# A change to a kernel

A Trainium2 kernel in raw Bass. Each change is traced through the code before it is run; then its result is given, and at the end why.

## The inputs

From the reference program:

~~~python
D_MODEL = 1024
BATCH = 1
SEQ = 256
DEPTH = 2
CHUNK = 128
N_SGU_GROUPS = 8
SGU_WIDTH = D_MODEL
SGU_GROUP = SGU_WIDTH // N_SGU_GROUPS
DIFF_HEAD_DIM = 64
N_DIFF_HEADS = D_MODEL // (2 * DIFF_HEAD_DIM)
DIFF_QK_WIDTH = N_DIFF_HEADS * 2 * DIFF_HEAD_DIM
DIFF_V_WIDTH = N_DIFF_HEADS * 2 * DIFF_HEAD_DIM
Q_BLOCK = 128
ROPE_THETA = 10000.0
N_BRANCH = 2
IN_WIDTH = 2 * SGU_WIDTH + 2 * DIFF_QK_WIDTH + DIFF_V_WIDTH + N_BRANCH * D_MODEL
SPLITS = [SGU_WIDTH, 2 * SGU_WIDTH, 2 * SGU_WIDTH + DIFF_QK_WIDTH,
          2 * SGU_WIDTH + 2 * DIFF_QK_WIDTH,
          2 * SGU_WIDTH + 2 * DIFF_QK_WIDTH + DIFF_V_WIDTH]
D_FF = 2816
ALPHA = (2.0 * DEPTH) ** 0.25
BETA = (8.0 * DEPTH) ** -0.25
LN_EPS = 1e-5
CHUNK_2 = 64
HEAD_DIM = 64
NORM_EPS = 1e-6
D_RWKV = D_MODEL // 2
N_RWKV_HEADS = D_RWKV // HEAD_DIM
D_CONV = D_MODEL // 2
CONV_WIDTH = 31
LORA_DECAY = 64
LORA_ICLR = 64
LORA_GATE = 128
GN_EPS = 1e-5 * HEAD_DIM
CONV_LN_EPS = 1e-5
N_C_LAYERS = DEPTH // 2
def setup_inputs(seed=0):
    out = dict(first_inputs(seed))
    for name, value in second_inputs(seed + 1).items():
        if name != "x":
            out[name + "_2"] = value
    return out
def setup_inputs(seed=0):
    import zlib
    import numpy as np
    out = dict(_drawn_inputs(seed))
    spreads = {}
    factors = {'gate_b': 8.0,
     'sgu_ln_g': 8.0,
     'sgu_ln_b': 8.0,
     'sgu_b': 8.0,
     'diff_ln_g': 8.0,
     'a_lnx_g_2': 4.812,
     'a_lnx_b_2': 3.525,
     'b_ln_g_2': 3.396,
     'b_ln_b_2': 3.613,
     'c_q_norm_g_2': 7.673,
     'c_k_norm_g_2': 8.0}
    for name, (base, spread) in spreads.items():
        noise = np.random.default_rng([zlib.crc32(name.encode()), seed]).standard_normal(out[name].shape)
        drawn = base * np.exp(spread * noise) if base else spread * noise
        out[name] = __import__('jax').numpy.asarray(drawn.astype(out[name].dtype))
    for name, factor in factors.items():
        out[name] = (out[name] * factor).astype(out[name].dtype)
    return out
~~~

## The kernel

This version passes the check below. Parts that the changes do not touch are left out, as marked.

~~~python
import math
from contextlib import ExitStack, contextmanager
import numpy as np
import concourse.bass as bass
import concourse.mybir as mybir
P = 128
T = 256
TB = T // P
D = 1024
KT = D // P
FF = 2816
STEP = 256
STEPS = FF // STEP
DEPTH = 2
HALF = 512
SLOTS = 6
UNIT = 2048
LN_EPS = 1e-5
RMS_EPS = 1e-6
ALPHA = (2.0 * DEPTH) ** 0.25
GROUPS = 8
DHEADS = 8
HD = 64
ROPE_THETA = 10000.0
NEG = -1e30
IN1 = 7168
COL_U, COL_Q, COL_V, COL_G = 0, 2048, 4096, 5120
RH = 8
LORA = 256
RW = 512
# ... lines 31 to 36 stand in the diff
DIFF_GENS = (11, 7)
class Counts:
    def __init__(self, engine, held):
        self.engine, self.held, self.loops = engine, held, []
        self.seen = {n: 1 for n in STARTED}
    def so_far(self, name):
        v = self.seen.get(name, 0)
        for i, per_pass in self.loops:
            if per_pass.get(name, 0):
                v = i * per_pass[name] + v
        return v
    def count(self, name, k=1):
        self.seen[name] = self.seen.get(name, 0) + k
    def next(self, name, k=1):
        self.count(name, k)
        return self.so_far(name)
    def hold(self):
        self.engine.sem_inc(self.held, 1)
    @contextmanager
    def loop(self, n, which):
        per_pass = PER_PASS.get(which, {})
        before = dict(self.seen)
        self.hold()
        with self.engine.Fori(0, n) as i:
            self.loops.append((i, per_pass))
            yield i
            self.loops.pop()
        grew = {k: v - before.get(k, 0) for k, v in self.seen.items() if v != before.get(k, 0)}
        assert grew == per_pass, (which, grew)
        for k, v in grew.items():
            self.seen[k] = before.get(k, 0) + n * v
PER_PASS = {
    "sp ffn": {"lo0": 1, "lo1": 1, "lo2": 1},
    "act ffn": {"ld0": 32, "used0": 1, "ld1": 32, "used1": 1, "ht_tr": 1, "ld2": 16, "used2": 1},
    "dve ffn": {"hi0": 1, "used0": 1, "lo0": 1, "hi1": 1, "used1": 1, "lo1": 1, "h_silu": 2, "ht_hi": 1, "hi2": 1, "used2": 1,
        "lo2": 1},
    "pe ffn": {"lo0": 1, "lo1": 1, "h_ready": 1, "ht_ready": 1, "lo2": 1},
}
USED = ("x", "w_in", "gate_b", "sgu_ln_g", "sgu_ln_b", "sgu_w", "sgu_b", "lam", "diff_ln_g", "w_branch", "w_out",
        "ffn_w1", "ffn_w3", "ffn_w2", "ln_g", "ln_b",
        "norm_gains_2", "ffn_w_gate_2", "ffn_w_up_2", "ffn_w_down_2", "a_w_in_2", "a_shift_mu_2",
        "a_decay_up_2", "a_decay_base_2", "a_iclr_up_2", "a_iclr_base_2", "a_gate_up_2", "a_k_k_2", "a_k_a_2",
        "a_r_k_2", "a_lnx_g_2", "a_lnx_b_2", "b_conv_w_2", "b_conv_b_2", "b_ln_g_2", "b_ln_b_2", "ab_w_out_2",
        "c_w_in_2", "c_forget_bias_2", "c_q_norm_g_2", "c_k_norm_g_2", "c_w_out_2")
def program(nc, a, out):
    f32, f32r, bf16 = mybir.dt.float32, mybir.dt.float32r, mybir.dt.bfloat16
    ACT = mybir.ActivationFunctionType
    ALU = mybir.AluOpType
    X = mybir.AxisListType.X
    ds = bass.ds
    ctx = ExitStack()
    ctx.enter_context(nc.allow_non_contiguous_dma("small parameters"))
# ... lines 89 to 94 left out
    wh = [sb(f"wh{s}", [P, UNIT], f32r)[:, :] for s in range(4)]
# ... lines 96 to 103 left out
    hTh = [sb("hTh", [P, 2, T], f32r)]
    hTl = [sb("hTl", [P, 2, T], f32r)]
# ... lines 106 to 117 left out
    bank = [ctx.enter_context(nc.psum_tensor(f"bank{i}", [P, HALF], f32)) for i in range(8)]
    def part(at, *shape):
        n = int(np.prod(shape))
# ... lines 121 to 131 left out
    for s, (f_at, h_at, l_at) in enumerate(((4096, 6144, 8192), (0, 10240, 12288)), 4):
        wf.append(part(f_at, UNIT))
        wh.append(over(f"wh{s}", h_at, UNIT)[:, :])
        wl.append(over(f"wl{s}", l_at, UNIT)[:, :])
    hTh.append(over("hTh1", 2048, 2, T))
    hTl.append(over("hTl1", 2560, 2, T))
# ... lines 138 to 166 left out
    negm_wide, identb = negm_f.bitcast(bf16), identb_f.bitcast(bf16)
    negm = negm_wide[:, P:T]
# ... lines 169 to 171 left out
    new("held", "start_ld", "const_ld", "warm", "zeros", "first_hi", "first_lo", "half", "pre_var", "pre_rstd")
# ... lines 173 to 181 left out
    new("sq", "x_new", "done", "head_var", "head_rstd", "c_ld", "sel_ready", "fsq", "fabs", "fln", "cumT_ready", "eT1_tr", "eT1_ready")
# ... lines 183 to 188 left out
    SEM = {n: ctx.enter_context(nc.semaphore(n)) for n in names}
# ... lines 190 to 212 left out
    k_grams = [part(at, 4, 2, P) for at in (0, 1024, 4096, 5120)]
    b_grams = [part(at, 4, P) for at in (10240, 10752, 8192, 8704)]
    w_s = part(13312, TB, RW)
    u_s = part(2048, TB, RW)
    y_rwkv = part(6144, TB, RW)
    y_conv = part(7168, TB, RW)
    y_sq = part(9216, TB, RW)
    yflat = y[:, :, :].rearrange("p b n -> p (b n)")
    def two(t):
        return t.rearrange("p (b n) -> p b n", b=TB)
    lora_q, lora_p, lora_m = (two(yflat[:, j * 512:(j + 1) * 512]) for j in range(3))
    loraT = yflat[:, 1536:2048].rearrange("p (w t) -> p w t", w=2)
    gluT = yflat[:, 0:4 * (CONV - 1 + T)].rearrange("p (c t) -> p c t", c=4)
    conv_g = yflat[:, 1152:1152 + RW]
    lora_up = hid[:, :, :].rearrange("p b n -> p (b n)")
    gate_up = sil[:, :, :].rearrange("p b n -> p (b n)")
    lnx_g, lnx_b = lora_up, gate_up
    k_k, k_a = (nc.alloc_sbuf_tensor_at(f"row{j}", [P, RW], f32, offset=hT_at + 4 * RW * j)[:, :] for j in range(2))
    mu_v, r_k = k_k, k_a
    gflat = gains[:, :, :].rearrange("p a n -> p (a n)")
    pair_t, pair_m = gflat[:, 0:P], gflat[:, P:2 * P]
    merge_m = [pair_m] + [gflat[:, (2 + m) * P:(3 + m) * P] for m in range(6)]
    gram_m = gflat[:, 8 * P:10 * P].rearrange("p (w t) -> p w t", w=2)
    cum_in, cum_ex = gflat[:, 10 * P:11 * P], gflat[:, 11 * P:12 * P]
    tot_m = gflat[:, 12 * P:12 * P + 2]
    h_sum, h_rstd, bonus = (gflat[:, 1544 + 16 * j:1560 + 16 * j] for j in range(3))
    tot_s = gflat[:, 1592:1596]
    state = k_k.rearrange("p (q n) -> p q n", q=4)
    N_t, D_t, DT_t, Z_t = ([wf[s][:, g * HALF:(g + 1) * HALF].rearrange("p (a t) -> p a t", a=4) for g in range(4)]
                           for s in (0, 3, 2, 1))
    rows_T = [nc.alloc_sbuf_tensor_at(f"rows_T{b}", [P, 4, 4, P], f32, offset=xT_at + 4 * KT * T * b) for b in range(TB)]
    ROW_A, ROW_R, ROW_B, ROW_K = range(4)
    start_bank, first_dt, z_bank, fill_bank = (1, 3, 4, 5), (6, 7, 4, 5), (1, 3), (0, 2)
    FILLS = [(kind, 4 * b + n if kind == "key" else 2 * b + n) for b in range(TB) for kind, count in (("beta", 2), ("key", 4))
             for n in range(count)]
    def merge_group(i):
        return 2 * (i // 12) + i % 2
    def merge_level(i):
        return i % 12 // 2 + 1
    def heads(t):
        return t.rearrange("p (h n) -> p h n", n=HD)
    def per_head(t):
        return t.rearrange("p (h a) -> p h a", a=1).broadcast_to([P, RH, HD])
    def both(t):
        return t.rearrange("p (a n) -> p a n", a=1).broadcast_to([P, TB, t.shape[1]])
    def four(t):
        return t.rearrange("p (a n) -> p a n", a=1).broadcast_to([P, 4, P])
    fqkT = part(0, 2, 8, T)
    fval = part(4096, TB, D)
    fgate = part(6144, TB, D)
    fsq_k = [fgate[:, b, HALF:D] for b in range(TB)]
    sel = part(12288, FOX, P)
# ... lines 265 to 271 stand in the diff
    fabs = hid.rearrange("p b n -> p (b n)")[0:FOX, 0:T]
# ... lines 273 to 279 stand in the diff
        c = Counts(sp, SEM["held"])
        def load(s, *pieces):
            sp.wait_ge(SEM[f"lo{s}"], c.so_far(f"lo{s}"))
            c.count(f"lo{s}")
            for dst, src in pieces:
                sp.dma_start(dst, src).then_inc(SEM[f"ld{s}"], 16)
        def rows(w):
            return w.rearrange("(k p) n -> p k n", p=P)
        def up_unit(w1, w3, j, s, h):
            dst = wf[s].rearrange("p (k n) -> p k n", k=4)
            load(s, *((dst[:, :, m * STEP:(m + 1) * STEP],
                       rows(w)[:, 4 * h:4 * h + 4, ds(j * STEP, STEP)]) for m, w in enumerate((w1, w3))))
        def up(w1, w3, j, s):
            for h in range(2):
                up_unit(w1, w3, j, s + h, h)
        def down(w2, j, s=2):
            load(s, (wf[s].rearrange("p (k n) -> p k n", k=2), rows(w2[ds(j * STEP, STEP), :])))
        def half_panel(w, col, s, h):
            load(s, (wf[s].rearrange("p (k n) -> p k n", k=4), rows(w)[:, 4 * h:4 * h + 4, ds(col, HALF)]))
        def panel(w, col, pair):
            for h in range(2):
                half_panel(w, col, 2 * pair + h, h)
        def ffn(w1, w3, w2, led=False, next_led=False, first=False):
            if not led:
                up(w1, w3, 0, 4)
            if not next_led:
                up(w1, w3, 1, 0)
            down(w2, 0)
            if first:
                constants_in()
            down(w2, STEPS - 1, 3)
            with c.loop(STEPS - 2, "sp ffn") as j:
                up(w1, w3, j + 2, 0)
                down(w2, j + 1)
        def constants_in():
            for dst, src in ((mhalf[:, :], a["c_mhalf"]), (cs, a["c_rope"]), (tri, a["c_tri"]), (laminit, a["c_laminit"]),
                             (negm_f, a["c_negm"]), (identb_f, a["c_identb"])):
                sp.dma_start(dst, src).then_inc(SEM["const_ld"], 16)
        sp.dma_start(ident[:, :], a["c_ident"]).then_inc(SEM["start_ld"], 16)
        sp.dma_start(x[:, :, :], a["x"][0].rearrange("(b p) n -> p b n", p=P)).then_inc(SEM["start_ld"], 16)
        for n in STARTED:
            sp.sem_inc(SEM[n], 1)
        for l in range(DEPTH):
            w1, w3, w2 = (a[n][l] for n in ("ffn_w1", "ffn_w3", "ffn_w2"))
            w_in, w_br, w_out = (a[n][l] for n in ("w_in", "w_branch", "w_out"))
            ffn(w1[0], w3[0], w2[0], first=l == 0)
            for n, pair in enumerate((2, 0, 1, 0, 1, 0, 1, 0, 1, 0, 1, 0, 1)):
                panel(w_in, n * HALF, pair)
            panel(w_br[0], 0, 0)
            panel(w_in, 13 * HALF, 1)
            panel(w_br[0], HALF, 1)
            for p in range(2):
# ... lines 332 to 364 left out
        load(4, (wf[4][:, 0:KT * FOX].rearrange("p (k n) -> p k n", k=KT), rows(wc)[:, :, 4 * D:4 * D + FOX]))
        for col, pair in ((HALF, 0), (D + HALF, 1), (2 * D + HALF, 0), (3 * D, 0), (3 * D + HALF, 1)):
            panel(wc, col, pair)
# ... lines 368 to 376 left out
    def _(pool):
# ... lines 378 to 425 left out
        copy = pool.tensor_copy
# ... lines 427 to 450 left out
        def shift(dst, src, got):
            pool.wait_ge(SEM["q_ready"], c.next("q_ready"))
            pool.dma_start(dst[1:P, :, :], src[0:P - 1, :, :]).then_inc(SEM[got], 16)
            pool.dma_start(dst[0:1, 1, :], src[P - 1:P, 0, :]).then_inc(SEM[got], 16)
        shift(lora_p, lora_q, "prev0_ld")
        for dst, src in ((gate_up, a["a_gate_up_2"][0]), (k_a, bcast_row(a["a_k_a_2"], RW)),
                         (iclr_base, bcast_row(a["a_iclr_base_2"], RW))):
            pool.dma_start(dst, src).then_inc(SEM["ab_ld"], 16)
        shift(kp, kq, "prev1_ld")
        for dst, src in ((convw_rows[0:31, :], a["b_conv_w_2"][0]), (convw_rows[31:32, :], a["b_conv_b_2"]),
                         (mu_r, bcast_row(mu[0:1, 0:RW], RW))):
            pool.dma_start(dst, src).then_inc(SEM["ab_ld"], 16)
        pool.wait_ge(SEM["kk_ready"], c.next("kk_ready"))
        pool.dma_start(mu_v, bcast_row(mu[0:1, 2 * RW:3 * RW], RW)).then_inc(SEM["late_ld"], 16)
        power(h_rstd, h_sum, 16, "head_var", "head_rstd")
        pool.wait_ge(SEM["k_new"], c.next("k_new"))
        pool.wait_ge(SEM["g_ready"], c.next("g_ready", TB))
        for dst, src in ((r_k, bcast_row(a["a_r_k_2"].rearrange("o h n -> o (h n)"), RW)),
                         (conv_g, bcast_row(a["b_ln_g_2"], RW)), (conv_b, bcast_row(a["b_ln_b_2"], RW)),
                         (lnx_g, bcast_row(a["a_lnx_g_2"], RW)), (lnx_b, bcast_row(a["a_lnx_b_2"], RW))):
            pool.dma_start(dst, src).then_inc(SEM["late_ld"], 16)
        shift(kp, kq, "prev0_ld")
        def product(dst, s0, s1, op=ALU.mult):
            pool.tensor_tensor(dst, s0, s1, op).then_inc(SEM["made"], 1)
            pool.wait_ge(SEM["made"], c.next("made"))
        shift(kp, kq, "prev1_ld")
        pool.wait_ge(SEM["late_ld"], c.next("late_ld", 16 * 6))
        pool.wait_ge(SEM["rk_ready"], c.next("rk_ready"))
        product(r_t, r_t, k_new)
        pool.tensor_tensor(r_t, r_t, both(r_k), ALU.mult).then_inc(SEM["rk_made"], 1)
        pool.wait_ge(SEM["bonus_done"], c.next("bonus_done"))
        for b in range(TB):
            product(heads(r_t[:, b, :]), heads(rv_t[:, b, :]), per_head(bonus[:, 8 * b:8 * b + 8]))
        product(r_t, r_t, both(lnx_b), ALU.add)
        product(r_t, r_t, g_t)
        pool.tensor_tensor(g_t, g_t, both(lnx_g), ALU.mult).then_inc(SEM["post_made"], 1)
        power(h_rstd[:, 0:8], h_sum[:, 0:8], 8, "head_var", "head_rstd")
        for b in range(TB):
            norm(b)
        power(h_rstd[:, 8:16], h_sum[:, 8:16], 8, "head_var", "head_rstd")
        pool.wait_ge(SEM["ya_ready"], c.next("ya_ready", TB))
        two_norms(0, 3, 0, 4)
        two_norms(0, 5, 1, 0)
        loads = [(fbias, a["c_forget_bias_2"].rearrange("o d -> d o")), (ones_c, a["c_ones"][0:FOX, 0:1])]
        for w, n in enumerate(("c_q_norm_g_2", "c_k_norm_g_2")):
            for m in range(2):
                loads.append((qk_gain[m * HD:(m + 1) * HD, w:w + 1], a[n].rearrange("o d -> d o")))
        for dst, src in loads:
            pool.dma_start(dst, src).then_inc(SEM["c_ld"], 16)
        two_norms(1, 1, 1, 2)
        def head_norms():
# ... lines 502 to 512 stand in the diff
        gains_load(g2[1, 5:6, :], g2[1, 5:6, :])
        for b in range(TB):
            norm(b)
    @block.scalar
    def _(act):
        c = Counts(act, SEM["held"])
        def prep(s, dmas=1):
            act.wait_ge(SEM[f"ld{s}"], c.next(f"ld{s}", 16 * dmas))
            act.wait_ge(SEM[f"used{s}"], c.so_far(f"used{s}"))
            c.count(f"used{s}")
            act.activation(wh[s], wf[s], ACT.Copy).then_inc(SEM[f"hi{s}"], 1)
        def take_x(b, banks=(6, 7)):
            for r in range(2):
                act.wait_ge(SEM["tr"], c.next("tr"))
                act.activation(xTh[:, 4 * r:4 * r + 4, b * P:(b + 1) * P],
                               bank[banks[r]][:, :].rearrange("p (k t) -> p k t", k=4), ACT.Copy).then_inc(SEM["xt_hi"], 1)
        def silu(b, bk):
            act.activation(sil[:, b, :], bank[bk][:, 0:STEP], ACT.Silu).then_inc(SEM["h_silu"], 1)
        def first_up(b, bk):
            act.wait_ge(SEM["up"], c.next("up"))
            silu(b, bk)
        def take_hidden(b, i):
            act.wait_ge(SEM["ht_tr"], c.next("ht_tr"))
            act.activation(hTh[i][:, :, b * P:(b + 1) * P],
                           bank[6][:, :].rearrange("p (k t) -> p k t", k=2)[:, :, b * P:(b + 1) * P], ACT.Copy)\
               .then_inc(SEM["ht_hi"], 1)
        def square_sum(b):
            if b == 0:
                act.wait_ge(SEM["half"], c.next("half"))
            else:
                act.wait_ge(SEM["used3"], c.so_far("used3"))
            for h in range(2):
                act.activation(y[:, b, h * HALF:(h + 1) * HALF], bank[2 * b + h][:, :], ACT.Square,
                               accum_out=ssq[:, 2 * b + h:2 * b + h + 1]).then_inc(SEM["sq"], 1)
        def new_square_sum(b):
            act.wait_ge(SEM["x_new"], c.next("x_new"))
            act.activation(y[:, b, :], x[:, b, :], ACT.Square, accum_out=ssq[:, 2 * b:2 * b + 1]).then_inc(SEM["sq"], 1)
        LN, RMS, LN_RMS = (False, False), (True, True), (False, True)
        def skewed_head(before):
            if before[0]:
                square_sum(1)
            prep(1, 2)
            prep(2)
            if before[1]:
                new_square_sum(1)
            first_up(0, 4)
            take_hidden(0, 1)
            first_up(0, 5)
            take_x(1)
            take_hidden(0, 0)
            act.wait_ge(SEM["used5"], c.so_far("used5"))
# ... lines 564 to 571 left out
        def take_both(i):
            act.wait_ge(SEM["ht_tr"], c.next("ht_tr"))
            act.activation(hTh[i][:, :, :], bank[6][:, :].rearrange("p (k t) -> p k t", k=2), ACT.Copy)               .then_inc(SEM["ht_hi"], 1)
        def first_head():
# ... lines 576 to 581 left out
            act.activation(wh[4][:, 0:half], wf[4][:, 0:half], ACT.Copy).then_inc(SEM["first_hi"], 1)
            act.activation(wh[4][:, half:UNIT], wf[4][:, half:UNIT], ACT.Copy).then_inc(SEM["hi4"], 1)
# ... lines 584 to 599 left out
        def ffn(before, after):
# ... lines 601 to 605 left out
            with c.loop(STEPS - 3, "act ffn"):
# ... lines 607 to 612 left out
                act.activation(hTh[0][:, :, :], bank[6][:, :].rearrange("p (k t) -> p k t", k=2), ACT.Copy)\
# ... lines 614 to 659 left out
        def preps(pair):
            prep(2 * pair)
            prep(2 * pair + 1)
# ... lines 663 to 868 left out
        def norm_in(s, at, half, squares=fsq):
# ... lines 870 to 876 left out
        def take_heads(w, half, banks=(6, 7)):
            for b in range(TB):
                act.wait_ge(SEM["rope_tr"], c.next("rope_tr"))
                act.activation(fqkT[:, w, 4 * half:4 * half + 4, b * P:(b + 1) * P],
# ... lines 881 to 907 left out
        act.activation(wh[4][:, 0:KT * FOX], wf[4][:, 0:KT * FOX], ACT.Copy).then_inc(SEM["hi4"], 1)
# ... lines 909 to 965 left out
    def _(dve):
        c = Counts(dve, SEM["held"])
        def low(s):
# ... lines 969 to 971 left out
            dve.tensor_tensor(wl[s], wf[s], wh[s].bitcast(f32), ALU.subtract).then_inc(SEM[f"lo{s}"], 1)
        def lows(pair):
            low(2 * pair)
            low(2 * pair + 1)
        def settle(ins):
            ins.then_inc(SEM["dve"], 1)
            dve.wait_ge(SEM["dve"], c.next("dve"))
# ... lines 979 to 987 left out
        def take_hidden(b, i):
            dve.wait_ge(SEM["ht_hi"], c.next("ht_hi"))
            at = slice(b * P, (b + 1) * P)
            dve.tensor_tensor(hTl[i][:, :, at], bank[6][:, :].rearrange("p (k t) -> p k t", k=2)[:, :, at],
                              hTh[i][:, :, at].bitcast(f32), ALU.subtract).then_inc(SEM["ht_ready"], 1)
# ... lines 993 to 997 left out
        def moments(src, b):
            for h in range(2):
                ins = dve.bn_stats(stats[:, h, :], src[:, b, h * HALF:(h + 1) * HALF])
            settle(ins)
            c.hold()
            settle(dve.bn_aggr(mv[:, b, :], stats[:, :, :].rearrange("p a b -> p (a b)")))
            dve.tensor_scalar(ve[:, b:b + 1], mv[:, b, 1:2], LN_EPS, None, ALU.add).then_inc(SEM["var"], 1)
        def normalise(dst, src, gb, b, to):
            settle(dve.scalar_tensor_tensor(src[:, b, :], src[:, b, :], mv[:, b, 0:1], gb[:, 0, :], ALU.subtract, ALU.mult))
# ... lines 1007 to 1020 left out
        class LayerNorm:
            def __init__(self, then_rms=False):
                self.then_rms, self.last, self.to_rms = then_rms, False, then_rms
            def variance(self, b):
# ... lines 1025 to 1028 left out
                settle(ins)
# ... lines 1030 to 1039 left out
        class RmsNorm:
            def __init__(self, factor, last=False):
                self.factor, self.last, self.to_rms = factor, last, not last
            def variance(self, b):
# ... lines 1044 to 1046 left out
                settle(dve.tensor_tensor(ssq[:, 2 * b:2 * b + 1], ssq[:, 2 * b:2 * b + 1], ssq[:, 2 * b + 1:2 * b + 2], ALU.add))
                dve.tensor_scalar(ve[:, b:b + 1], ssq[:, 2 * b:2 * b + 1], 1.0 / (D * self.factor ** 2),
                                  RMS_EPS / self.factor ** 2, ALU.mult, ALU.add).then_inc(SEM["var"], 1)
            def scaled(self, b):
# ... lines 1051 to 1056 left out
                settle(ins)
# ... lines 1058 to 1064 left out
        def take_both(i):
            dve.wait_ge(SEM["ht_hi"], c.next("ht_hi"))
            dve.tensor_tensor(hTl[i][:, :, :], bank[6][:, :].rearrange("p (k t) -> p k t", k=2),
                              hTh[i][:, :, :].bitcast(f32), ALU.subtract).then_inc(SEM["ht_ready"], 1)
        def first_head(half):
# ... lines 1070 to 1072 left out
            dve.tensor_tensor(wl[4][:, 0:cols], wf[4][:, 0:cols], wh[4][:, 0:cols].bitcast(f32), ALU.subtract)\
# ... lines 1074 to 1077 left out
            dve.tensor_tensor(wl[4][:, cols:UNIT], wf[4][:, cols:UNIT], wh[4][:, cols:UNIT].bitcast(f32), ALU.subtract)\
# ... lines 1079 to 1117 left out
        def ffn(before, after, half, first=False):
# ... lines 1119 to 1123 left out
            with c.loop(STEPS - 3, "dve ffn"):
# ... lines 1125 to 1130 left out
                dve.tensor_tensor(hTl[0][:, :, :], bank[6][:, :].rearrange("p (k t) -> p k t", k=2),
                                  hTh[0][:, :, :].bitcast(f32), ALU.subtract).then_inc(SEM["ht_ready"], 1)
# ... lines 1133 to 1164 left out
        dve.memset(sil[:, 0, 0:P], 0.0).then_inc(SEM["zeros"], 1)
        for l in range(DEPTH):
# ... lines 1167 to 1186 left out
            settle(dve.tensor_tensor(lam4[:, :, 0, :], lam4[:, :, 0, :], lam4[:, :, 1, :], ALU.mult))
            dve.tensor_reduce(lam_c[:, 0:2], lam4[:, :, 0, :], X, ALU.add).then_inc(SEM["lam_s"], 1)
            for n in range(4):
                p, at = n % 2, 1 - n % 2
                dve.wait_ge(SEM[f"used{2 * at + 1}"], c.so_far(f"used{2 * at + 1}"))
                for b in range(TB):
                    src = bank[2 * b + at][:, :].rearrange("p (h m d) -> p h m d", m=2, d=HD // 2)
                    r2 = rope2.rearrange("p (h m d) -> p h m d", m=2, d=HD // 2)
                    cos = cs[:, 0:1, b, :].broadcast_to([P, 8, HD])
# ... lines 1196 to 1198 left out
                    for m in range(2):
                        ins = dve.tensor_tensor(r2[:, :, m, :], src[:, :, 1 - m, :],
                                                sin[:, :, m, :].broadcast_to([P, 8, HD // 2]), ALU.mult)
# ... lines 1202 to 1204 left out
                    else:
                        settle(ins)
# ... lines 1207 to 1210 left out
            settle(dve.tensor_tensor(lam_c[:, 2:3], lam_c[:, 1:2], lam_c[:, 0:1], ALU.subtract))
            settle(dve.tensor_tensor(lam_c[:, 2:3], lam_c[:, 2:3], laminit[:, l, 0:1], ALU.subtract))
            for r in range(2):
                dve.wait_ge(SEM["sgw_tr"], c.next("sgw_tr"))
                dve.tensor_tensor(sgu_wT[:, 4 * r:4 * r + 4, :], bank[4 + r][:, :].rearrange("p (g t) -> p g t", g=4),
                                  tri[:, :].rearrange("p (a t) -> p a t", a=1).broadcast_to([P, 4, P]), ALU.mult)\
# ... lines 1217 to 1237 left out
            def combine():
                dve.wait_ge(SEM["e_ready"], c.next("e_ready", 4))
                settle(dve.reciprocal(att[:, 8:12], att[:, 4:8]))
                settle(dve.tensor_scalar(att[:, 9:12:2], att[:, 9:12:2], lam_c[:, 2:3], None, ALU.mult))
                dve.tensor_scalar(e_t[:, 1, 0:P], e_t[:, 1, 0:P], att[:, 9:10], None, ALU.mult)
                settle(dve.tensor_scalar(e_t[:, 1, P:P + T], e_t[:, 1, P:P + T], att[:, 11:12], None, ALU.mult))
# ... lines 1244 to 1272 left out
            settle(dve.tensor_scalar(orstd, orstd, laminit[:, l, 1:2], None, ALU.mult))
            dve.wait_ge(SEM["o_out"], c.next("o_out", 8))
            yh = y[:, :, :].rearrange("p b (h e) -> p (b h) e", e=P)
            def heads_out(b):
                hs = slice(8 * b, 8 * b + 8)
                settle(dve.tensor_tensor(yh[:, hs, :], yh[:, hs, :],
                                         orstd[:, hs].rearrange("p (h a) -> p h a", a=1).broadcast_to([P, 8, P]), ALU.mult))
                dve.tensor_tensor(yh[:, hs, :], yh[:, hs, :], dgain.rearrange("p (a e) -> p a e", a=1).broadcast_to([P, 8, P]),
                                  ALU.mult).then_inc(SEM["hb_ready"], 1)
            def gate_out(br, p, b):
# ... lines 1283 to 1291 left out
                else:
                    settle(ins)
# ... lines 1294 to 1336 left out
        def unmixed(dst, mu, at, s=None):
# ... lines 1338 to 1355 left out
        settle(mixed_in(k_new, kp, "prev1_ld"))
# ... lines 1357 to 1360 left out
        settle(dve.tensor_reduce(h_sum, kq.rearrange("p b (h n) -> p (b h) n", n=HD), X, ALU.add))
# ... lines 1362 to 1372 left out
        settle(dve.tensor_tensor(kk_h, kk_h, h_rstd.rearrange("p (h a) -> p h a", a=1).broadcast_to([P, 16, HD]), ALU.mult))
# ... lines 1374 to 1384 left out
        settle(dve.scalar_tensor_tensor(kq, beta, -1.0, both(k_a), ALU.add, ALU.mult))
# ... lines 1386 to 1390 left out
        settle(dve.scalar_tensor_tensor(beta, beta, -1.0, kappa, ALU.mult, ALU.mult))
# ... lines 1392 to 1397 left out
        settle(mixed_in(r_t, kp, "prev0_ld"))
# ... lines 1399 to 1431 left out
        def take_gram(f):
# ... lines 1433 to 1435 left out
            if kind == "key":
                dve.tensor_tensor(k_grams[n // 2][:, 2 * (n % 2):2 * (n % 2) + 2, :, :],
                                  o.rearrange("p (a w t) -> p a w t", a=2, w=2),
                                  gram_m.rearrange("p (a w) t -> p a w t", a=1).broadcast_to([P, 2, 2, P]), ALU.mult)\
# ... lines 1440 to 1443 left out
        def centred(b):
            dve.wait_ge(SEM["y_mm"], c.next("y_mm"))
            s, o = h_sum[:, 8 * b:8 * b + 8], bank[2 + b][:, :]
            settle(dve.tensor_reduce(s, heads(o), X, ALU.add))
            settle(dve.tensor_scalar(s, s, -1.0 / HD, None, ALU.mult))
            dve.tensor_tensor(heads(y_rwkv[:, b, :]), heads(o), per_head(s), ALU.add).then_inc(SEM["yc_ready"], 1)
        def first_state():
# ... lines 1451 to 1454 left out
            for o in range(2):
                f = slice(o * HD, (o + 1) * HD)
                ins = dve.scalar_tensor_tensor(state[f, :, f], bank[0][f, 0:256].rearrange("p (q n) -> p q n", q=4),
                                               1.0 / small_scale, tot_s[f, :].rearrange("p (q a) -> p q a", a=1).broadcast_to([HD, 4, HD]),
# ... lines 1459 to 1489 left out
        def spread(b):
            dve.wait_ge(SEM["yc_sq"], c.next("yc_sq"))
            s = h_sum[:, 8 * b:8 * b + 8]
            settle(dve.tensor_reduce(s, heads(y_sq[:, b, :]), X, ALU.add))
            dve.tensor_scalar(s, s, 1.0 / HD, GN_EPS, ALU.mult, ALU.add).then_inc(SEM["head_var"], 1)
        def gated_y(b):
            t = y_rwkv[:, b, :]
            dve.wait_ge(SEM["head_rstd"], c.next("head_rstd"))
            settle(dve.tensor_tensor(heads(t), heads(t), per_head(h_rstd[:, 8 * b:8 * b + 8]), ALU.mult))
            settle(dve.tensor_tensor(t, t, g_t[:, b, :], ALU.mult))
            dve.tensor_tensor(t, t, r_t[:, b, :], ALU.add).then_inc(SEM["ya_ready"], 1)
        def conv_stats(b):
            settle(dve.bn_stats(stats[:, 0, :], bank[6 + b][:, :]))
            c.hold()
            settle(dve.bn_aggr(mv[:, b, :], stats[:, 0, :]))
            dve.tensor_scalar(ve[:, b:b + 1], mv[:, b, 1:2], LN_EPS, None, ALU.add).then_inc(SEM["var"], 1)
            settle(dve.scalar_tensor_tensor(y_conv[:, b, :], bank[6 + b][:, :], mv[:, b, 0:1], conv_g, ALU.subtract, ALU.mult))
# ... lines 1507 to 1540 left out
        def head_squares(squares=fsq):
            for b in range(TB):
                dve.wait_ge(SEM["fsq"], c.next("fsq"))
                settle(dve.tensor_reduce(fss[:, b, :], squares[b].rearrange("p (h d) -> p h d", d=HD), X, ALU.add))
                dve.tensor_scalar(fss[:, b, :], fss[:, b, :], 1.0 / HD, RMS_EPS, ALU.mult, ALU.add).then_inc(SEM["head_var"], 1)
        def scale_heads(half):
            for b in range(TB):
                dve.wait_ge(SEM["head_rstd"], c.next("head_rstd"))
                t = y[:, b, half * HALF:(half + 1) * HALF].rearrange("p (h d) -> p h d", d=HD)
                dve.tensor_tensor(t, t, frs[:, b, :].rearrange("p (h a) -> p h a", a=1).broadcast_to([P, 8, HD]), ALU.mult)\
                   .then_inc(SEM["rope"], 1)
        def norm_heads(half):
            head_squares()
            scale_heads(half)
        def half_x(b, r, bk):
            dve.wait_ge(SEM["xt_hi"], c.next("xt_hi"))
            at = slice(4 * r, 4 * r + 4), slice(b * P, (b + 1) * P)
            dve.tensor_tensor(xTl[:, at[0], at[1]], bank[bk][:, :].rearrange("p (k t) -> p k t", k=4),
                              xTh[:, at[0], at[1]].bitcast(f32), ALU.subtract).then_inc(SEM["xt_ready"], 1)
        def maxima(h):
            q = h % 2
            dve.wait_ge(SEM[f"s_ready{q}"], c.next(f"s_ready{q}"))
            for j in range(4):
                at = slice(0, P) if j < 2 else slice(P, P + T)
                ins = dve.tensor_reduce(fatt[q][:, j:j + 1], bank[score_banks[q][j % 2]][:, at], X, ALU.max, negate=True)
            ins.then_inc(SEM["smax"], 1)
        def inverses(h):
            dve.wait_ge(SEM["e_ready"], c.next("e_ready", 4))
            settle(dve.reciprocal(fatt[h % 2][:, 8:12], fatt[h % 2][:, 4:8]))
        def take_turned():
            dve.wait_ge(SEM["eT1_tr"], c.next("eT1_tr"))
            dve.tensor_copy(feT[:, 1, :, :], bank[7][:, 0:384].rearrange("p (k t) -> p k t", k=3)).then_inc(SEM["eT1_ready"], 1)
        def take_output(h):
            dve.wait_ge(SEM["o_ready"], c.next("o_ready"))
            dve.tensor_tensor(y[:, :, h * P:(h + 1) * P].rearrange("p b (m e) -> p b m e", m=2),
                              bank[6][:, 0:T].rearrange("p (b m e) -> p b m e", b=TB, m=2),
                              fatt[h % 2][:, 8:12].rearrange("p (b m a) -> p b m a", b=TB, a=1).broadcast_to([P, TB, 2, HD]),
                              ALU.mult).then_inc(SEM["o_out"], 1)
            c.count("o_out")
        def gate_outputs(half):
            dve.wait_ge(SEM["gen0"], c.next("gen0"))
            dve.wait_ge(SEM["o_out"], c.so_far("o_out"))
            at = slice(half * HALF, (half + 1) * HALF)
            for b in range(TB):
                dve.tensor_tensor(y[:, b, at], y[:, b, at], fgate[:, b, at], ALU.mult).then_inc(SEM["hb_ready"], 1)
        head_squares()
        c.count("gen1")
        dve.wait_ge(SEM["hi4"], c.next("hi4"))
        c.count("used4")
        at = slice(0, KT * FOX)
        dve.tensor_tensor(wl[4][:, at], wf[4][:, at], wh[4][:, at].bitcast(f32), ALU.subtract).then_inc(SEM["lo4"], 1)
        scale_heads(0)
        head_squares(fsq_k)
        scale_heads(1)
        c.count("gen0")
        dve.wait_ge(SEM["c_ld"], c.next("c_ld", 16 * 7))
        settle(dve.tensor_scalar(qk_gain[:, 0:1], qk_gain[:, 0:1], HD ** -0.5, None, ALU.mult))
        dve.wait_ge(SEM["used4"], c.so_far("used4"))
        dve.tensor_scalar(flog, bank[1][0:FOX, 0:T], fbias, None, ALU.add).then_inc(SEM["gen1"], 1)
        dve.wait_ge(SEM["gen1"], c.next("gen1"))
        dve.scalar_tensor_tensor(fabs, flog, -1.0, flog, ALU.mult, ALU.max).then_inc(SEM["fabs"], 1)
        lows(0)
# ... lines 1603 to 1608 stand in the diff
        c.count("gen0")
        lows(1)
        maxima(0)
        low(0)
        inverses(0)
        c.count("gen0")
        norm_heads(1)
        maxima(1)
        take_turned()
        low(1)
        inverses(1)
        take_output(0)
        maxima(2)
        take_turned()
        low(2)
        inverses(2)
        take_output(1)
        c.count("gen0")
        norm_heads(1)
        maxima(3)
        take_turned()
        low(3)
        low(0)
        inverses(3)
        take_output(2)
        c.count("gen0")
        maxima(4)
        take_turned()
        low(1)
        inverses(4)
        take_output(3)
        maxima(5)
        take_turned()
        low(0)
        inverses(5)
        take_output(4)
        maxima(6)
        take_turned()
        gate_outputs(0)
        low(1)
        inverses(6)
        take_output(5)
        maxima(7)
        take_turned()
        low(2)
        inverses(7)
        take_output(6)
        half_x(0, 0, 4)
        half_x(1, 0, 5)
        take_turned()
        take_output(7)
        gate_outputs(1)
# ... lines 1661 to 1676 left out
    def _(pe):
# ... lines 1678 to 1682 left out
        def tile(s, k, q, b, o):
            r = slice(q * HALF, (q + 1) * HALF)
            t = slice(b * P, (b + 1) * P)
            return three(o, xTh[:, k, t], xTl[:, k, t], wh[s][:, r], wl[s][:, r], k == 0, k == KT - 1)
        def unit(s, h, b, o, tiles=(0, 1, 2, 3)):
# ... lines 1688 to 1700 left out
        def free(at, taken=True):
# ... lines 1702 to 1706 left out
        def panel(pair, at):
            free(at)
            for h in range(2):
                whole_unit(2 * pair + h, h, outs(at))
# ... lines 1711 to 1726 left out
        def down(s, i, b, ks, first=False, last=False):
            t = slice(b * P, (b + 1) * P)
            for k in ks:
                for n in range(2):
                    r = slice(k * D + n * HALF, k * D + (n + 1) * HALF)
                    ins = three(bank[2 * b + n][:, :], hTh[i][:, k, t], hTl[i][:, k, t], wh[s][:, r], wl[s][:, r],
# ... lines 1733 to 1863 left out
        pe.wait_ge(SEM["zeros"], c.next("zeros"))
        busy(12, 0, sil[:, 0, 0:P])
        pe.wait_ge(SEM["start_ld"], c.next("start_ld", 16 * 2))
        for l in range(DEPTH):
# ... lines 1868 to 1900 left out
            def scores(h):
                q = h % 2
                for at, t, n in ((0, slice(0, P), P), (P, slice(P, T), T)):
# ... lines 1904 to 1907 left out
                    for m in range(2):
                        ins = pe.matmul(o[m][:, n - P:n], identb, negm, start=False, stop=True)
# ... lines 1910 to 2013 left out
        for k in range(KT):
            for b in range(TB):
                t = slice(b * P, (b + 1) * P)
                r = slice(k * 256, (k + 1) * 256)
                ins = three(bank[2 * b][:, 0:256], xTh[:, k, t], xTl[:, k, t], wh[0][:, r], wl[0][:, r], k == 0, k == KT - 1)
# ... lines 2019 to 2027 left out
        for at, m in ((6, cum_in), (4, cum_ex)):
# ... lines 2029 to 2045 left out
        def turn_rows(g, pair, bk):
            for i in range(2):
                q = 2 * (g % 2) + i
                for w, t in enumerate(pair):
# ... lines 2050 to 2196 left out
                ins = pe.transpose(bank[bk][:, q * P:(q + 1) * P], src[:, q * P:(q + 1) * P], ident[:, :])
            ins.then_inc(SEM["tr"], 1)
        def part_unit(s, h, b, bk, start, stop):
            if b == 0:
                pe.wait_ge(SEM[f"lo{s}"], c.next(f"lo{s}"))
            t = slice(b * P, (b + 1) * P)
            for q in range(4):
                k = 4 * h + q
                r = slice(q * HALF, (q + 1) * HALF)
                ins = three(bank[bk][:, :], xTh[:, k, t], xTl[:, k, t], wh[s][:, r], wl[s][:, r], start and q == 0, stop and q == 3)
            if b:
                ins.then_inc(SEM[f"used{s}"], 1)
            return ins
        busy(14, 1, ident[:, :])
        pe.wait_ge(SEM["yb_ready"], c.next("yb_ready"))
        turn_half(y_conv[:, 0, :], 6)
        busy(4, 1, ident[:, :])
        pe.wait_ge(SEM["ya_ready"], c.next("ya_ready"))
        turn_half(y_rwkv[:, 0, :], 4)
        x_in()
        part_unit(1, 1, 0, 0, True, False)
        pe.wait_ge(SEM["yb_ready"], c.next("yb_ready"))
        turn_half(y_conv[:, 1, :], 7)
        part_unit(2, 1, 0, 1, True, False)
        pe.wait_ge(SEM["ya_ready"], c.next("ya_ready"))
        turn_half(y_rwkv[:, 1, :], 5)
        x_in()
        x_in()
        part_unit(0, 0, 0, 0, False, True)
        part_unit(3, 0, 0, 1, False, True).then_inc(SEM["half"], 1)
        part_unit(1, 1, 1, 2, True, False)
        pe.wait_ge(SEM["yc_ready"], c.next("yc_ready", TB))
        part_unit(2, 1, 1, 3, True, False)
        x_in()
        part_unit(0, 0, 1, 2, False, True)
        turn(0, y, "x_ready")
        part_unit(3, 0, 1, 3, False, True)
        ffn(y, "x_ready", y)
        ffn(y, "x_ready", y)
        into_mixer(y)
        def turn_heads(half, banks=(6, 7)):
            for b in range(TB):
                pe.wait_ge(SEM["rope"], c.next("rope"))
                for q in range(4):
                    ins = pe.transpose(bank[banks[b]][:, q * P:(q + 1) * P],
                                       y[:, b, half * HALF + q * P:half * HALF + (q + 1) * P], ident[:, :])
                ins.then_inc(SEM["rope_tr"], 1)
        def heads_in():
            pe.wait_ge(SEM["qk_ready"], c.next("qk_ready", 2))
        def scores(h):
            q = h % 2
            for at, t, n in ((0, slice(0, P), P), (P, slice(P, T), T)):
# ... lines 2249 to 2261 stand in the diff
            pe.wait_ge(SEM["o_out"], c.so_far("o_out"))
            c.count("o_out")
            for m, bk, to in ((1, 7, "eT1_tr"), (0, 6, "a_tr")):
                for j in range(3):
                    ins = pe.transpose(bank[bk][:, j * P:(j + 1) * P], fe_t[:, m, j * P:(j + 1) * P], ident[:, :])
                ins.then_inc(SEM[to], 1)
        def outputs(h):
            pe.wait_ge(SEM["aT_ready"], c.next("aT_ready"))
            pe.wait_ge(SEM["eT1_ready"], c.next("eT1_ready"))
            for b in range(TB):
                for m in range(2):
                    o = bank[6][:, (2 * b + m) * HD:(2 * b + m + 1) * HD]
                    for j in range(b + 1):
                        ins = pe.matmul(o, feT[:, m, b + j, :], fval[:, j, h * P + m * HD:h * P + (m + 1) * HD],
                                        start=(j == 0), stop=(j == b))
            ins.then_inc(SEM["o_ready"], 1)
        def half_turn(b, r, bk):
            pe.wait_ge(SEM["hb_ready"], c.next("hb_ready"))
            for q in range(4):
                k = 4 * r + q
                ins = pe.transpose(bank[bk][:, q * P:(q + 1) * P], y[:, b, k * P:(k + 1) * P], ident[:, :])
            ins.then_inc(SEM["tr"], 1)
        free(1)
        pe.wait_ge(SEM["lo4"], c.next("lo4"))
        for k in range(KT):
            r = slice(k * FOX, (k + 1) * FOX)
            ins = three(bank[1][0:FOX, 0:T], wh[4][:, r], wl[4][:, r], xTh[:, k, :], xTl[:, k, :], k == 0, k == KT - 1)
        ins.then_inc(SEM["used4"], 1)
        free(0)
        whole_unit(2, 0, outs(0))
        turn_heads(0)
        whole_unit(3, 1, outs(0))
        heads_in()
        turn_heads(1)
        pe.wait_ge(SEM["gen1"], c.so_far("gen1"))
        free(0)
        whole_unit(0, 0, outs(0))
        heads_in()
        pe.wait_ge(SEM["cumT_ready"], c.next("cumT_ready"))
        pe.wait_ge(SEM["sel_ready"], c.next("sel_ready"))
        scores(0)
        whole_unit(1, 1, outs(0))
        scores(1)
        turn_pairs()
        free(0)
        whole_unit(2, 0, outs(0))
        outputs(0)
        scores(2)
        turn_pairs()
        turn_heads(1, (1, 3))
        whole_unit(3, 1, outs(0))
# ... lines 2313 to 2330 left out
        outputs(4)
        scores(6)
        turn_pairs()
        free(0)
        whole_unit(2, 0, outs(0))
        outputs(5)
        scores(7)
        turn_pairs()
        whole_unit(3, 1, outs(0))
        outputs(6)
        half_turn(0, 0, 4)
        half_turn(1, 0, 5)
        turn_pairs()
        x_in()
        unit(0, 0, 0, bank[1][:, :])
        outputs(7)
        free(0, False)
        unit(2, 0, 0, bank[0][:, :])
        half_turn(0, 1, 7)
        half_turn(1, 1, 6)
        for _ in range(2):
            x_in()
        unit(1, 1, 0, bank[1][:, :])
        unit(3, 1, 0, bank[0][:, :]).then_inc(SEM["half"], 1)
        x_in()
        unit(0, 0, 1, bank[3][:, :])
        unit(2, 0, 1, bank[2][:, :])
        unit(1, 1, 1, bank[3][:, :])
        turn(0, y, "x_ready")
        unit(3, 1, 1, bank[2][:, :])
        ffn(y, "x_ready", None)
    ctx.close()
def constants():
    f = np.float32
    def bf16(t):
        return (t.astype(f).view(np.uint32) >> 16).astype(np.uint16).view(f)
    pos = np.arange(T, dtype=f)
    inv = (f(ROPE_THETA) ** (-np.arange(0, HD, 2, dtype=f) / f(HD))).astype(f)
    ang = pos[:, None] * inv[None, :]
    cos, sin = np.cos(ang).astype(f), np.sin(ang).astype(f)
    rope = np.stack([np.concatenate([cos, cos], 1), np.concatenate([-sin, sin], 1)])
    r = np.arange(P)
    lam = np.array([0.8 - 0.6 * math.exp(-0.3 * l) for l in range(DEPTH)])
    before, up_to = r[:, None] < r[None, :], r[:, None] <= r[None, :]
    first = r[:, None] < HD
    masks = []
    for m in range(7):
        n = 1 << m
        merged = (r[:, None] // (2 * n) == r[None, :] // (2 * n)) & (r[:, None] // n % 2 == 1) & (r[None, :] // n % 2 == 0)
        masks.append((merged | (r[:, None] == r[None, :])).astype(f))
    masks = [masks[0].T] + masks + [2.0 ** 40 * before, 2.0 ** 40 * up_to, up_to.astype(f) - first, before.astype(f) - first,
# ... lines 2382 to 2388 stand in the diff
        "c_rope": np.ascontiguousarray(rope.reshape(2, TB, P, HD).transpose(2, 0, 1, 3)),
        "c_tri": (r[:, None] <= r[None, :]).astype(f),
        "c_laminit": np.ascontiguousarray(np.broadcast_to(np.stack([lam, 1 - lam], 1).astype(f), (P, DEPTH, 2))),
        "c_negm": bf16(np.concatenate([np.zeros((P, P)), np.where(r[None, :] <= r[:, None], 0, NEG)], 1)),
        "c_identb": bf16(np.eye(P)),
    }
def kernel(**inputs):
    import concourse.bacc as bacc
    from concourse.bass_utils import run_bass_kernel_spmd
    nc = bacc.Bacc("TRN2", target_bir_lowering=False, num_devices=1)
    arrays = {n: np.ascontiguousarray(v) for n, v in inputs.items() if n in USED}
    arrays.update(constants())
    f32 = mybir.dt.float32
    a = {n: nc.dram_tensor(f"in_{n}", v.shape, f32, kind="ExternalInput").ap() for n, v in arrays.items()}
    out = nc.dram_tensor("out", (1, T, D), f32, kind="ExternalOutput").ap()
    program(nc, a, out)
    got = run_bass_kernel_spmd(nc, [{f"in_{n}": v for n, v in arrays.items()}], core_ids=[0])
    return got.results[0]["out"]
~~~

## The check

Each version is built for the chip and then run in the instruction-level simulator with its race detector on. The run must end, and the outputs must be finite and agree with the reference within bounds. A version can fail by a data race, a semaphore race, a deadlock, NaN or inf, wrong values, a read of memory that it has not written, or a refusal by the build. The simulator fills memory that was never written with NaN and refuses most reads of bytes that still belong to an earlier tile.

## Change 1, to the kernel above

~~~diff
--- before.py
+++ after.py
@@ -31,6 +31,7 @@
 CONV = 31
 GN_EPS = 1e-5 * HD
 FOX = 16
+SEL = P
 DECAY = -math.exp(-0.5)
 STARTED = [f"{n}{s}" for n in ("lo", "used") for s in range(SLOTS)] + [
     "gen0", "gen1", "s_ready0", "s_ready1", "a_ready", "a_tr", "o_out"]
@@ -265,7 +266,8 @@
     fe_t = part(12288, 2, 384)
     feT = part(13056, 2, 3, P)
     fatt = [part(13824 + 16 * q, 16) for q in range(2)]
-    cumh, cuml = hTh[0][0:FOX, 0, :], hTl[0][0:FOX, 0, :]
+    cum = hTh[0][0:SEL, 0, :]
+    cumh, cuml = hTh[0][0:FOX, 0, :], hTh[0][32:32 + FOX, 0, :]
     fbias = part(14368, 1)[0:FOX, :]
     ones_c = part(14400, 1)[0:FOX, :]
     flog = part(14576, T)[0:FOX, :]
@@ -273,7 +275,7 @@
     qk_gain = part(14448, 2)
     fss = part(14832, TB, 8)
     frs = part(14848, TB, 8)
-    selr = wh[5][0:FOX, :].rearrange("p (a t) -> p a t", a=FOX)
+    selr = wh[5][0:SEL, :].rearrange("p (a t) -> p a t", a=FOX)
     fsq = (rope1, rope2)
     @block.sync
     def _(sp):
@@ -502,11 +504,11 @@
             for b in range(TB):
                 power(frs[:, b, :], fss[:, b, :], 8, "head_var", "head_rstd")
         pool.wait_ge(SEM["used5"], c.next("used5", 3))
-        pool.dma_start(sel[0:FOX, :, :], a["c_sel"]).then_inc(SEM["c_ld"], 16)
+        pool.dma_start(sel[0:SEL, :, :], a["c_sel"]).then_inc(SEM["c_ld"], 16)
         head_norms()
         head_norms()
         pool.wait_ge(SEM["c_ld"], c.next("c_ld", 16 * 7))
-        copy(selr, sel[0:FOX, :, :]).then_inc(SEM["sel_ready"], 1)
+        copy(selr, sel[0:SEL, :, :]).then_inc(SEM["sel_ready"], 1)
         head_norms()
         head_norms()
         two_norms(1, 3, 1, 4)
@@ -1603,6 +1605,7 @@
         dve.wait_ge(SEM["fln"], c.next("fln"))
         settle(dve.scalar_tensor_tensor(flog, flog, 0.0, fabs, ALU.min, ALU.subtract))
         settle(dve.tensor_tensor_scan(fabs, ones_c.broadcast_to([FOX, T]), flog, 0.0, ALU.mult, ALU.add))
+        settle(dve.memset(cum.bitcast(f32), 0.0))
         settle(dve.tensor_scalar(cumh, fabs, -1.0, None, ALU.mult))
         dve.scalar_tensor_tensor(cuml, fabs, -1.0, cumh.bitcast(f32), ALU.mult, ALU.subtract)\
            .then_inc(SEM["cumT_ready"], 1)
@@ -2249,13 +2252,12 @@
                 o = [bank[score_banks[q][m]][:, at:at + n] for m in range(2)]
                 for m in range(2):
                     pair = selr[:, 2 * h + m, :]
-                    pe.matmul(o[m], pair, cumh[:, 0:n], start=True, stop=False)
-                    pe.matmul(o[m], pair, cuml[:, 0:n], start=False, stop=False)
+                    pe.matmul(o[m], pair, cum[:, 0:n], start=True, stop=False)
+                for m in range(2):
+                    pe.matmul(o[m][:, n - P:n], identb, negm, start=False, stop=False)
                 for m in range(2):
                     f = slice(m * HD, (m + 1) * HD)
-                    pe.matmul(o[m], fqkT[f, 0, h, t], fqkT[f, 1, h, 0:n], start=False, stop=False)
-                for m in range(2):
-                    ins = pe.matmul(o[m][:, n - P:n], identb, negm, start=False, stop=True)
+                    ins = pe.matmul(o[m], fqkT[f, 0, h, t], fqkT[f, 1, h, 0:n], start=False, stop=True)
             ins.then_inc(SEM[f"s_ready{q}"], 1)
         def turn_pairs():
             pe.wait_ge(SEM["e_ready"], c.next("e_ready", 4))
@@ -2382,7 +2384,8 @@
                                     ~first, first]
     return {
         "c_masks": np.concatenate([np.asarray(m, f) for m in masks], 1),
-        "c_sel": np.broadcast_to(np.eye(FOX, dtype=f)[:, :, None], (FOX, FOX, P)).copy(),
+        "c_sel": np.broadcast_to(((r[:, None] < 48) & (r[:, None] // 16 != 1) & (r[:, None] % 16 == r[None, 0:FOX])).astype(f)
+                                 [:, :, None], (SEL, FOX, P)).copy(),
         "c_ones": np.ones((P, P), f),
         "c_ident": np.eye(P, dtype=f),
         "c_mhalf": np.concatenate([np.full((P, P), -0.5, f), np.full((P, 1), HD ** -0.5, f)], 1),
~~~

### Trace

1. The hunks, in order.
 - `SEL = P`: a new constant, 128.
 - `cum = hTh[0][0:SEL, 0, :]` is new. `cumh` stays at partitions 0:16, and `cuml` moves from `hTl[0][0:16]` to `hTh[0][32:48]`.
 - `selr` grows from 16 to 128 partitions of `wh[5]`.
 - Pool: the `c_sel` DMA into `sel` and the `copy` into `selr` grow to 128 partitions. Semaphores `c_ld` and `sel_ready` are unchanged.
 - DVE: a settled `memset` of `cum` is added before `cumh`.
 - PE `scores`: one selector matmul with K=128 replaces two with K=16. The mask matmul moves ahead of q·k, and `stop=True` moves to q·k.
 - `c_sel` changes from (16,16,128) to (128,16,128) with a new pattern.

2. Selector contents. Row p, column a holds 1 where p < 48, p//16 != 1 and p%16 == a. For a=0 the rows are 0 and 32, for a=5 they are 5 and 37, and for a=15 they are 15 and 47. Rows 16..31 and 48..127 are zero. Each comparison is parenthesised, and `r[None, 0:FOX]` is (1,16), so the broadcast gives (128,16) and then (128,16,128). The rows chosen are exactly where `cumh` (0..15) and `cuml` (32..47) live.

3. Shapes into the matmul. `pair = selr[:, 2 * h + m, :]` is [128,128], for h=0, a middle h=3 (indices 6, 7) and h=7 (14, 15, the last of 16). The moving operand `cum[:, 0:n]` is [128,128] or [128,256], and `hTh` is [P,2,T], so 256 columns exist. The result per column is 1·hi + 1·lo plus zeros, the old sum.

4. Can a zero weight meet an unwritten or non-finite value? The idle rows of `cum` would hold FFN leftovers without a write. `settle(dve.memset(cum.bitcast(f32), 0.0))` covers all 128 partitions and 256 columns. The idle rows of `selr` come from a DMA of 128 full rows and a 128-row copy. No idle row is left unwritten.

5. DVE order inside the new block. The page on VectorE warns that a dependent read on the same engine needs a semaphore. The scan into `fabs` is settled, the memset is settled, and `cumh` is settled before `cuml` reads it. The memset overlaps both later writes, and its `settle` waits for it first. `cuml` increments `cumT_ready` last, and PE executes `pe.wait_ge(SEM["cumT_ready"], ...)` before `scores(0)`. All three writes of `cum` are finished by then.

6. Legality of `cuml`. Its inputs `fabs` and `cumh` both start at partition 0, so the hang the Trainium skill describes, for two SBUF inputs in different quadrants, does not arise. The output starts at partition 32, a quadrant boundary, with 16 partitions. The skill's model of held instructions treats an output in another quadrant as an ordinary wait, so the instruction is sound.

7. Is the float32 `memset` of bytes later read as f32r acceptable to the build? The `bitcast(f32)` form on a slice is used by the line below it, as a read. The bytes are zero, which any rounding leaves alone, and the halves that matter are written by f32r outputs. The Trainium skill does not say that a builder traces the dtype of producers. This stays a residual risk, not a shown refusal.

8. Space of the wider `sel`. `part(12288, FOX, P)` covers columns 12288..14335. Inside it lie `fe_t` (12288..13055), `feT` (13056..13823) and `fatt` (13824..13855). `fbias` at 14368, `ones_c` at 14400, `qk_gain` at 14448 and `flog` at 14576 are beyond it. The columns are unchanged; only partitions 16..127 are new.

9. Could the wider DMA hit live data? The same columns are `wl[5]` (l_at 12288), read by PE across partitions. `pool.wait_ge(SEM["used5"], c.next("used5", 3))` stands before the DMA. The old write on partitions 0..15 already conflicted with every printed tile there that includes those partitions, and all the printed ones do. The same ordering therefore serves the other 112 partitions. `fatt`, `fe_t` and `feT` are written only downstream of `s_ready`, hence after `scores(0)`, which waits on `sel_ready`. The copy has consumed `sel` by that point.

10. `selr` in `wh[5]` (10240..12287) follows the same argument: the `used5` wait protects the copy. `b_grams` at 10240 and 10752 belongs to the earlier RWKV part. The final FFN's rewrite of slot 5 already spanned all partitions against the old reads of rows 0..15.

11. `c_ld` count: six loads in the list plus `c_sel` give 7×16 = 112, matching both waits `16 * 7`. DVE and Pool therefore wait for the full set, whatever the size of the transfer.

12. `hTh[0]` before and after. Earlier FFN reads and writes span all its partitions, so the old `cumh` write needed the same order as the memset, which sits just ahead of it on the same engine. The printed `take_hidden` writes follow `ht_tr` from PE transposes issued after `scores(7)`, and the page on TensorE says matmuls complete in program order. The next owner cannot overtake the readers.

13. PSUM flags. For at=0, n=128, o[0] and o[1] sit in two banks. The start matmul covers the whole of o[m] and sets the bits; the mask adds on columns n-P..n, here all 128; q·k adds on all. For at=128, n=256, the second start clears bits in the bank but not the finished columns 0..127, and the mask adds on the last 128 columns only. No two groups are open in one bank.

14. Values under the new order. Masked entries become cum − 1e30, and adding q·k leaves about −1e30, finite as before. Unmasked entries add 0.

15. Row tiles. q·k for m=0 uses rows 0..63 into one bank and for m=1 rows 64..127 into the other. The page on PSUM warns only about different row tiles in the same bank. The next matmul uses all 128 rows. Does `s_ready`, now on q·k m=1, cover m=0? The TensorE page states concurrent tiles complete in program order, so an increment on the last one is sound.

16. Weighing. No race, count or value fault follows from the printed lines. The riskiest new access is the 128-partition matmul read of `cum`, closed by the settled `memset` and `cumT_ready`. What remains is the builder's view of a float32 memset feeding an f32r operand, and aliases in omitted lines. The forecast is a pass.

Verdict before the run: it passes the check (chance of passing: 80 in 100).

### Result

The version passed the check.

## Why change 1 passed

A near version failed with a data race:

~~~text
PsumBankConflict: PSUM bank conflict (core 0): PE WRITE(bank5) and the earlier PE WRITE(bank5) both use PSUM bank 5, partitions 0-31, and nothing orders them: the earlier instruction is PE instruction #9552 and engine PE is only synchronized with PE instructions through #9526. PSUM collision: two Tensor Engine matmuls from different row tiles (stationary operands at SBUF partitions 0 and 64, tiling mode 64x128) write the same PSUM bank quadrant (partitions 0-127 and 0-127) without ordering. The PE array runs different row tiles of one tiling mode concurrently; on trn2 this is NRT error 1004 (PSUM_COLLISION) at 4 or more fp32 columns per matmul and silently wrong sums at 1-2 columns.
[cut]
~~~

From that version to this one:

~~~diff
--- before.py
+++ after.py
@@ -32,5 +32,5 @@
 GN_EPS = 1e-5 * HD
 FOX = 16
-SEL = 48
+SEL = P
 DECAY = -math.exp(-0.5)
 STARTED = [f"{n}{s}" for n in ("lo", "used") for s in range(SLOTS)] + [
@@ -268,5 +268,5 @@
     fatt = [part(13824 + 16 * q, 16) for q in range(2)]
     cum = hTh[0][0:SEL, 0, :]
-    cumh, cuml = hTh[0][0:FOX, 0, :], hTh[0][SEL - FOX:SEL, 0, :]
+    cumh, cuml = hTh[0][0:FOX, 0, :], hTh[0][32:32 + FOX, 0, :]
     fbias = part(14368, 1)[0:FOX, :]
     ones_c = part(14400, 1)[0:FOX, :]
@@ -2385,5 +2385,5 @@
     return {
         "c_masks": np.concatenate([np.asarray(m, f) for m in masks], 1),
-        "c_sel": np.broadcast_to(np.concatenate([np.eye(FOX, dtype=f), np.zeros((SEL - 2 * FOX, FOX), f), np.eye(FOX, dtype=f)])
+        "c_sel": np.broadcast_to(((r[:, None] < 48) & (r[:, None] // 16 != 1) & (r[:, None] % 16 == r[None, 0:FOX])).astype(f)
                                  [:, :, None], (SEL, FOX, P)).copy(),
         "c_ones": np.ones((P, P), f),
~~~

A place that could have broken is the seam between the two passes of `scores`. The last matmul of pass `at=0` is q·k for m=1: stationary rows 64..127, into `o[1]`. Pass `at=128` then opens with the selector for m=0, and the selector for m=1 writes that same bank. q·k now comes last.

The line that keeps this right is `SEL = P`. Through `selr` and `cum` it makes the selector contract over all 128 partitions, so it is not a row tile at all.

With `SEL = 48` the near version's selector starts at partition 0 in tiling mode 64x128, the mode of q·k. The message names operands at partitions 0 and 64 in mode 64x128, both writing bank5 unordered. The pair is the selector and q·k for m=1 of pass `at=0`; the message does not name the lines.

The deciding rule is in the message and in the PSUM page, which agree: two row tiles of one tiling mode must not write one bank quadrant unordered. In the passing kernel before the change the selectors contracted over 16 rows, not 48.

On a chip. No chip run of this version is shown, and a pass in the simulator leaves that open.

The trace in hindsight. The forecast was right. Step 15 decided it: it states the row-tile rule and closes the seam with "The next matmul uses all 128 rows", which is what `SEL = P` gives. Step 16 nevertheless ranked the read of `cum` as the riskiest access, though the near run broke on a row-tile conflict. Step 7 places the `bitcast(f32)` read on the line below the `memset`, but it is two lines below, after the `cumh` line. The counts recompute: `sel` covers 12288..14335, the `c_ld` total is 7×16 = 112, and the selected rows are 0..15 and 32..47. The pass settles step 7's doubt about a float32 `memset` feeding an f32r operand, as far as build and simulator go. Step 9 rests partly on left-out lines, since the writers of `fe_t` are not printed, and step 13 takes separate banks for `o[0]` and `o[1]` while `score_banks` is not printed.

To carry over. When matmuls that accumulate into one PSUM bank are reordered or given a new contraction size, check each pair, not only neighbours, across loop passes too, for different row tiles of one tiling mode writing that bank. A full 128-row contraction avoids being such a tile.
